# A change to a kernel

A Trainium2 kernel in Tile. Each change is traced through the code before it is run; then its result is given, and at the end why.

## The inputs

From the reference program:

~~~python
D_MODEL = 1024
BATCH = 1
SEQ = 256
DEPTH = 2
EPS = 1e-6
NEG_BIG = -1e30
CONV_A_WIDTH = D_MODEL
CONV_A_K = 3
ATTN_HEADS = 16
HEAD_DIM = 64
ATTN_WIDTH = ATTN_HEADS * HEAD_DIM
ROT_DIM = HEAD_DIM // 4
ROPE_THETA = 500000.0
DILATED_PATTERNS = ((128, 1), (512, 4), (2048, 16))
Q_BLOCK = 128
SSD_EXPAND = 2
SSD_WIDTH = SSD_EXPAND * D_MODEL
SSD_HEAD_DIM = 64
SSD_HEADS = SSD_WIDTH // SSD_HEAD_DIM
SSD_GROUPS = 4
SSD_STATE = 128
SSD_CONV_K = 5
SSD_CHUNK = 128
SSD_CONV_DIM = SSD_WIDTH + 2 * SSD_GROUPS * SSD_STATE
N_BRANCH = 3
D_FF = 4 * D_MODEL
IN_SIZES = (3 * CONV_A_WIDTH, 3 * ATTN_WIDTH, SSD_WIDTH, SSD_CONV_DIM, 2 * SSD_HEADS, N_BRANCH * D_MODEL)
D_IN_PROJ = 3 * CONV_A_WIDTH + 3 * ATTN_WIDTH + SSD_WIDTH + SSD_CONV_DIM + 2 * SSD_HEADS + N_BRANCH * D_MODEL
kernel_name = "hybrid_conv_dilattn_ssd_encoder"
_drawn_inputs = setup_inputs
def setup_inputs(seed: int = 0) -> dict:
    key = jax.random.key(seed)
    ks = jax.random.split(key, 20)
    f32 = jnp.float32
    nrm = lambda k, shape, scale: jax.random.normal(k, shape, f32) * scale
    x = jax.random.normal(ks[0], (BATCH, SEQ, D_MODEL), f32)
    offsets = jax.random.randint(ks[1], (BATCH, 1), 0, 1024, dtype=jnp.int32)
    positions = offsets + jnp.arange(SEQ, dtype=jnp.int32)[None, :]
    dt_init = jnp.exp(jax.random.uniform(ks[9], (DEPTH, 2, SSD_HEADS), f32, math.log(1e-3), math.log(1e-1)))
    return {
        "x": x,
        "positions": positions,
        "mix_norm_w": 1.0 + nrm(ks[2], (DEPTH, D_MODEL), 0.02),
        "w_in": nrm(ks[3], (DEPTH, D_MODEL, D_IN_PROJ), D_MODEL ** -0.5),
        "conv_a_w": nrm(ks[4], (DEPTH, CONV_A_K, CONV_A_WIDTH), CONV_A_K ** -0.5),
        "w_a_out": nrm(ks[5], (DEPTH, CONV_A_WIDTH, D_MODEL), CONV_A_WIDTH ** -0.5),
        "w_b_out": nrm(ks[6], (DEPTH, ATTN_WIDTH, D_MODEL), ATTN_WIDTH ** -0.5),
        "ssd_conv_w": nrm(ks[7], (DEPTH, SSD_CONV_K, SSD_CONV_DIM), SSD_CONV_K ** -0.5),
        "ssd_conv_b": nrm(ks[8], (DEPTH, SSD_CONV_DIM), 0.02),
        "ssd_a_log": jnp.log(jax.random.uniform(ks[10], (DEPTH, 2, SSD_HEADS), f32, 1.0, 16.0)),
        "ssd_dt_bias": dt_init + jnp.log(-jnp.expm1(-dt_init)),
        "ssd_d": 1.0 + nrm(ks[11], (DEPTH, SSD_HEADS), 0.02),
        "ssd_norm_w": 1.0 + nrm(ks[12], (DEPTH, SSD_WIDTH), 0.02),
        "w_c_out": nrm(ks[13], (DEPTH, SSD_WIDTH, D_MODEL), SSD_WIDTH ** -0.5),
        "w_o": nrm(ks[14], (DEPTH, D_MODEL, D_MODEL), D_MODEL ** -0.5),
        "mlp_norm_w": 1.0 + nrm(ks[15], (DEPTH, D_MODEL), 0.02),
        "w_ff1": nrm(ks[16], (DEPTH, D_MODEL, D_FF), D_MODEL ** -0.5),
        "w_ff2": nrm(ks[17], (DEPTH, D_FF, D_MODEL), D_FF ** -0.5),
        "final_norm_w": 1.0 + nrm(ks[18], (D_MODEL,), 0.02),
    }
def setup_inputs(seed=0):
    import zlib
    import numpy as np
    out = dict(_drawn_inputs(seed))
    spreads = {}
    factors = {'ssd_conv_b': 3.032, 'ssd_d': 8.0, 'ssd_norm_w': 4.662, 'final_norm_w': 2.91}
    for name, (base, spread) in spreads.items():
        noise = np.random.default_rng([zlib.crc32(name.encode()), seed]).standard_normal(out[name].shape)
        drawn = base * np.exp(spread * noise) if base else spread * noise
        out[name] = __import__('jax').numpy.asarray(drawn.astype(out[name].dtype))
    for name, factor in factors.items():
        out[name] = (out[name] * factor).astype(out[name].dtype)
    return out
~~~

## The kernel

This version passes the check below.

~~~python
import heapq
import math
from contextlib import ExitStack
import numpy as np
import concourse.bass as bass
import concourse.tile as tile
from concourse import mybir
from concourse._compat import with_exitstack
F32 = mybir.dt.float32
F32R = mybir.dt.float32r
I32 = mybir.dt.int32
AF = mybir.ActivationFunctionType
ALU = mybir.AluOpType
PSUM = bass.MemoryType.PSUM
P = 128
D = 1024
S = 256
DEPTH = 2
KT = 8
HEADS = 16
FF = 4 * D
EPS = 1e-6
C_MIXW, C_MLPW, C_CONVA, C_SCW, C_SCB, C_SNW, C_SD, C_DTB, C_ALOG, C_SGN = (
    0, 8, 16, 40, 160, 184, 200, 216, 217, 218)
NSMALL = 219
K_ID, K_CNT, K_TRI, K_MSK, K_SEL, K_INVF, K_ROT, K_ROTC, K_RSGN = (
    0, 128, 640, 1152, 1408, 1472, 1473, 1474, 1475)
NCONST = 1476
SWAP = [j + 8 if j < 8 else j - 8 if j < 16 else j for j in range(32)]
TWO_PI = 2.0 * math.pi
PRIO_W = 300
T2 = 5
ATT_DELAY = 5
SSD_EVERY = 3
Y_DELAY = 6
SSD_RESUME = 5
SSD_START = 4
GN_DELAY = 9, 9
GN_DELAY2 = 6, 5
MASK_PE = (0,)
def _bits(v, n):
    m, e = math.frexp(v)
    return math.ldexp(round(m * 2.0**n), e - n)
PI_1 = _bits(TWO_PI, 11)
PI_2 = _bits(TWO_PI - PI_1, 11)
PI_3 = TWO_PI - PI_1 - PI_2
class Slots:
    def __init__(self):
        self.now, self.seq, self.heap = 0, 0, []
    def launch(self, job, delay=0):
        heapq.heappush(self.heap, (self.now + delay, self.seq, job))
        self.seq += 1
    def tick(self):
        self.now += 1
        while self.heap and self.heap[0][0] <= self.now:
            _, seq, job = heapq.heappop(self.heap)
            d = next(job, None)
            if d is not None:
                heapq.heappush(self.heap, (self.now + max(d, 1), seq, job))
    def until(self, done):
        while not done():
            assert self.heap
            self.tick()
@with_exitstack
def trunk_kernel(ctx: ExitStack, tc: tile.TileContext, xT, pos, wst, wdt, small, fin, consts, out):
    nc = tc.nc
    PE, ACT, DVE, POOL = nc.tensor, nc.scalar, nc.vector, nc.gpsimd
    cpool = ctx.enter_context(tc.tile_pool(name="cpool", bufs=1))
    b8 = ctx.enter_context(tc.tile_pool(name="b8", bufs=10))
    wraw = ctx.enter_context(tc.tile_pool(name="wraw", bufs=5))
    wspl = ctx.enter_context(tc.tile_pool(name="wspl", bufs=3))
    tmp = ctx.enter_context(tc.tile_pool(name="tmp", bufs=1))
    psp = ctx.enter_context(tc.tile_pool(name="psp", bufs=1, space=PSUM))
    ctx.enter_context(tc.manual_schedule(engines={mybir.EngineType.PE}))
    x = cpool.tile([P, KT, S], F32, name="x")
    cst = cpool.tile([P, NCONST], F32, name="cst")
    sm = [cpool.tile([P, NSMALL], F32, name=f"sm{l}") for l in range(DEPTH)]
    finw = cpool.tile([P, KT], F32, name="finw")
    posi = cpool.tile([P, S], I32, name="posi")
    FIRST = 10**6
    with tc.high_priority(offset=FIRST):
        nc.scalar.dma_start(sm[0], small[0])
    for c2, rank in enumerate((0, 2, 4, 5)):
        with tc.high_priority(offset=FIRST - 10000 * rank):
            nc.sync.dma_start(x[:, 2 * c2 : 2 * c2 + 2, :], xT[:, 2 * c2 : 2 * c2 + 2, :])
    with tc.high_priority(offset=FIRST - 60000):
        nc.sync.dma_start(cst, consts)
    nc.gpsimd.dma_start(posi, pos.to_broadcast([P, S]))
    nc.gpsimd.dma_start(sm[1], small[1])
    nc.gpsimd.dma_start(finw, fin)
    ident = cst[:, K_ID : K_ID + 128]
    cntm = cst[:, K_CNT : K_CNT + 512].rearrange("p (q k) -> p q k", q=2)
    tri = cst[:, K_TRI : K_TRI + 512].rearrange("p (j l) -> p j l", j=4)
    ones = cpool.tile([P, 2], F32, name="ones")
    POOL.memset(ones, 1.0)
    epsc = cpool.tile([P, 1], F32, name="epsc")
    POOL.memset(epsc, EPS)
    sel = cpool.tile([P, 64], F32R, name="sel")
    identr = cpool.tile([P, P], F32R, name="identr")
    mskr = cpool.tile([P, 4, P], F32R, name="mskr")
    cosT = cpool.tile([P, S], F32, name="cosT")
    sinT = cpool.tile([P, S], F32, name="sinT")
    def constants():
        ACT.copy(sel, cst[:, K_SEL : K_SEL + 64])
        ACT.copy(identr, ident)
        for j in range(4):
            ACT.copy(mskr[:, j, :], cst[:, K_MSK + 128 * (j // 2) : K_MSK + 128 * (j // 2) + 128])
    def bank(tag, bufs):
        return psp.tile([P, 512], F32, name=tag, tag=tag, bufs=bufs)
    def mmbank():
        return bank("mm", 3)
    def big(name, dt=F32R):
        return b8.tile([P, 8, 256], dt, name=name, tag="b8")
    def t2k(name):
        return tmp.tile([P, 2, 256], F32, name=name, tag="t2", bufs=T2)
    def halves(ps):
        return ps.rearrange("p (h s) -> p h s", h=2)
    slots = Slots()
    tick = slots.tick
    class Stream:
        def __init__(self, l):
            self.l, self.i = l, 0
        def load(self, src):
            rank = {(0, 1): 1, (0, 2): 3}.get((self.l, self.i))
            with tc.high_priority(offset=FIRST - 10000 * rank if rank else PRIO_W):
                raw = wraw.tile([P, 1024], F32, name="raw")
                nc.sync.dma_start(raw, src)
            with tc.high_priority(offset=PRIO_W):
                wh = wspl.tile([P, 1024], F32R, name="wh")
                wl = wspl.tile([P, 1024], F32R, name="wl")
                n = 512 if rank else 1024
                for i in range(0, 1024, n):
                    split_to(wh[:, i : i + n], wl[:, i : i + n], raw[:, i : i + n])
            return wh, wl
        def next(self):
            p, h = divmod(self.i, 2)
            self.i += 1
            return self.load(wst[self.l, p][:, h * 1024 : h * 1024 + 1024])
    def split_to(dst_h, dst_l, src):
        ACT.copy(dst_h, src)
        DVE.tensor_tensor(dst_l, src, dst_h.bitcast(F32), ALU.subtract)
    def product(ps, w, r, first=True, last=True):
        wh, wl = (t.rearrange("p (k c) -> p k c", k=8) for t in w)
        rh, rl = r
        for kt in range(8):
            PE.matmul(ps, wh[:, kt, :], rh[:, kt, :], start=first and kt == 0, stop=False)
            PE.matmul(ps, wh[:, kt, :], rl[:, kt, :], start=False, stop=False)
            PE.matmul(ps, wl[:, kt, :], rh[:, kt, :], start=False, stop=last and kt == 7)
            if kt % 4 == 3:
                tick()
    def chunks(st, n, r, kbs=None):
        ps = mmbank()
        for h in range(n):
            if kbs is None:
                product(ps[:, h * 256 : h * 256 + 256], st.next(), r)
            else:
                for kb in range(kbs):
                    product(ps[:, h * 256 : h * 256 + 256], st.next(), r[kb], kb == 0, kb == kbs - 1)
        return halves(ps)[:, 0:n, :]
    GROUPS = [(0, 2), (2, 2), (4, 2), (6, 1), (7, 1)]
    class Squares:
        def __init__(self):
            self.acc = tmp.tile([P, 2, 256], F32, name="sqa", bufs=2)
            self.n = 0
            self.late = []
        def add(self, c, late=False):
            n = c.shape[1]
            if late:
                sq = t2k("sq")
                ACT.activation(sq[:, 0, :], c[:, 0, :], AF.Square)
                self.late.append(sq[:, 0, :])
                return
            if self.n == 0:
                assert n == 2
                ACT.activation(self.acc, c, AF.Square)
            else:
                sq = t2k("sq")
                ACT.activation(sq[:, 0:n, :], c, AF.Square)
                a = self.acc[:, 0:n, :]
                DVE.tensor_tensor(a, a, sq[:, 0:n, :], ALU.add)
            self.n += n
        def mean(self, n, sqrt):
            parts = [self.acc[:, h, :] for h in range(2)] + self.late
            if not self.late:
                DVE.tensor_tensor(parts[0], parts[0], parts[1], ALU.add)
                parts = parts[:1]
            ps = bank("pt", 1)
            for i, a in enumerate(parts):
                for t in range(2):
                    PE.matmul(ps[:, t : t + 1], a[:, t * 128 : t * 128 + 128], ones[:, 0:1],
                              start=i == 0 and t == 0, stop=i == len(parts) - 1, skip_group_check=True)
            ms = tmp.tile([P, 2], F32, name="ms", bufs=2)
            rs = tmp.tile([P, 2], F32, name="rs", bufs=2)
            if sqrt:
                ACT.activation(ms, ps[:, 0:2], AF.Sqrt, bias=epsc, scale=1.0 / n)
            else:
                DVE.tensor_scalar(ms, ps[:, 0:2], 1.0 / n, EPS, ALU.mult, ALU.add)
            DVE.reciprocal(rs, ms)
            return rs
    def bcast_tokens(rs):
        ps = bank("pt", 1)
        for t in range(2):
            PE.matmul(ps[:, t * 128 : t * 128 + 128], rs[:, t : t + 1].to_broadcast([P, P]), ident,
                      start=True, stop=True)
        return ps[:, 0:256]
    def scaled_split(dst, kt, wcol):
        h, lo = dst
        ACT.activation(h[:, kt, :], x[:, kt, :], AF.Copy, scale=wcol)
        DVE.scalar_tensor_tensor(lo[:, kt, :], x[:, kt, :], wcol, h[:, kt, :].bitcast(F32),
                                 ALU.mult, ALU.subtract)
    def rotary_tables():
        pf = tmp.tile([P, S], F32, name="pf", tag="rt0")
        DVE.tensor_copy(pf, posi)
        ang = tmp.tile([P, S], F32, name="ang", tag="rt1")
        DVE.tensor_scalar(ang, pf, cst[:, K_INVF : K_INVF + 1], None, ALU.mult)
        MAG = 1.5 * 2.0**23
        k = tmp.tile([P, S], F32, name="rk", tag="rt2")
        DVE.tensor_scalar(k, ang, 1.0 / TWO_PI, MAG, ALU.mult, ALU.add)
        DVE.tensor_scalar(k, k, MAG, None, ALU.subtract)
        kh = tmp.tile([P, S], F32, name="rkh", tag="rt3")
        MAG2 = MAG * 4096.0
        DVE.tensor_scalar(kh, k, MAG2, None, ALU.add)
        DVE.tensor_scalar(kh, kh, MAG2, None, ALU.subtract)
        kl = tmp.tile([P, S], F32, name="rkl", tag="rt0")
        DVE.tensor_tensor(kl, k, kh, ALU.subtract)
        for kk, c in ((kh, PI_1), (kl, PI_1), (kh, PI_2), (kl, PI_2), (k, PI_3)):
            DVE.scalar_tensor_tensor(ang, kk, -c, ang, ALU.mult, ALU.add)
        lim = 3.1415925
        DVE.tensor_scalar(ang, ang, lim, -lim, ALU.min, ALU.max)
        sn = tmp.tile([P, S], F32, name="sn", tag="rt2")
        ACT.activation(sn, ang, AF.Sin)
        DVE.tensor_scalar(sinT, sn, cst[:, K_RSGN : K_RSGN + 1], None, ALU.mult)
        DVE.scalar_tensor_tensor(ang, ang, -1.0, ang, ALU.mult, ALU.max)
        DVE.tensor_scalar(ang, ang, -1.0, math.pi / 2, ALU.mult, ALU.add)
        cs = tmp.tile([P, S], F32, name="cs", tag="rt3")
        ACT.activation(cs, ang, AF.Sin)
        DVE.tensor_scalar(cosT, cs, cst[:, K_ROT : K_ROT + 1], cst[:, K_ROTC : K_ROTC + 1], ALU.mult, ALU.add)
    def layer(l, xw, squares):
        prm = sm[l]
        def col(c):
            return prm[:, c : c + 1]
        st = Stream(l)
        done = set()
        uh, ul = u = big("uh"), big("ul")
        norm = {}
        def norm_job():
            norm["rs"] = rs = squares.mean(D, True)
            yield 3
            pn = bcast_tokens(rs)
            for kt in range(KT):
                uf = tmp.tile([P, S], F32, name="uf", tag="cacc", bufs=2)
                DVE.scalar_tensor_tensor(uf, x[:, kt, :], col(C_MIXW + kt), pn, ALU.mult, ALU.mult)
                split_to(uh[:, kt, :], ul[:, kt, :], uf)
            if l == 0:
                constants()
                rotary_tables()
            done.add("u")
        slots.launch(norm_job(), 3)
        v = big("v", F32)
        vv = v.rearrange("p a b -> p (a b)").rearrange("p (t c) -> p t c", t=2)
        for c in range(4):
            ps = mmbank()
            ws = st.next(), st.next()
            for t in range(2):
                o_ = ps[:, t * 256 : t * 256 + 256]
                us = slice(t * 128, t * 128 + 128)
                for kb, w in enumerate(ws):
                    wh, wl = (t_.rearrange("p (k c) -> p k c", k=4) for t_ in w)
                    for k in range(4):
                        kt = 4 * kb + k
                        PE.matmul(o_, xw[0][:, kt, us], wh[:, k, :], start=kt == 0, stop=False)
                        PE.matmul(o_, xw[0][:, kt, us], wl[:, k, :], start=False, stop=False)
                        PE.matmul(o_, xw[1][:, kt, us], wh[:, k, :], start=False, stop=kt == 7)
                    tick()
            for t in range(2):
                ACT.activation(vv[:, t, c * 256 : c * 256 + 256], ps[:, t * 256 : t * 256 + 256], AF.Copy,
                               scale=norm["rs"][:, t : t + 1])
        assert "u" in done
        ssd = {}
        def dt_job(ps):
            r_ = tmp.tile([P, S], F32, name="dt_r", tag="rt0")
            DVE.tensor_scalar(r_, ps, col(C_DTB), None, ALU.add)
            ab = tmp.tile([P, S], F32, name="dt_ab", tag="rt1")
            DVE.scalar_tensor_tensor(ab, r_, -1.0, r_, ALU.mult, ALU.max)
            ex = tmp.tile([P, S], F32, name="dt_ex", tag="rt2")
            ACT.activation(ex, ab, AF.Exp, scale=-1.0)
            zero = tmp.tile([P, 1], F32, name="zero")
            dtcol = tmp.tile([P, 1], F32, name="dtcol")
            DVE.tensor_scalar(zero, ab[:, 0:1], 0.0, None, ALU.min)
            ACT.activation(dtcol, col(C_ALOG), AF.Exp, bias=zero)
            DVE.tensor_tensor(dtcol, dtcol, col(C_SGN), ALU.mult)
            DVE.tensor_scalar(ab, ex, 2.0, None, ALU.add)
            rc = tmp.tile([P, S], F32, name="dt_rc", tag="rt3")
            DVE.reciprocal(rc, ab)
            DVE.tensor_tensor(ex, ex, rc, ALU.mult)
            w_ = tmp.tile([P, S], F32, name="dt_w", tag="rt1")
            DVE.tensor_tensor(w_, ex, ex, ALU.mult)
            pl = tmp.tile([P, S], F32, name="dt_p", tag="rt3")
            DVE.tensor_scalar(pl, w_, 1.0 / 15.0, None, ALU.mult)
            for c in (13.0, 11.0, 9.0, 7.0, 5.0, 3.0):
                DVE.scalar_tensor_tensor(pl, pl, 1.0 / c, w_, ALU.add, ALU.mult)
            DVE.scalar_tensor_tensor(pl, pl, 1.0, ex, ALU.add, ALU.mult)
            DVE.tensor_scalar(r_, r_, 0.0, None, ALU.max)
            DVE.scalar_tensor_tensor(pl, pl, 2.0, r_, ALU.mult, ALU.add)
            DVE.tensor_scalar(pl, pl, dtcol, None, ALU.mult)
            yield 16
            tp = bank("pt", 1)
            for t in range(2):
                PE.transpose(tp[:, t * 128 : t * 128 + 128], pl[:, t * 128 : t * 128 + 128], ident)
            tpv = tp[:, 0:256].rearrange("p (t c) -> p t c", t=2)
            dtt = tmp.tile([P, 2, 128], F32, name="dtt", tag="rt2")
            DVE.tensor_scalar(dtt[:, :, 0:64], tpv[:, :, 0:64], 1.18e-38, None, ALU.max)
            DVE.tensor_copy(dtt[:, :, 64:128], tpv[:, :, 64:128])
            lnd = tmp.tile([P, 2, 64], F32, name="lnd")
            ACT.activation(lnd, dtt[:, :, 0:64], AF.Ln)
            yield 6
            pc = bank("pt", 1)
            pcv = pc[:, 0:128].rearrange("p (t c) -> p t c", t=2)
            for t in range(2):
                for d in range(2):
                    PE.matmul(pcv[:, t, d * 32 : d * 32 + 32], tri[:, 2 * d + t, :],
                              dtt[:, t, 64 + d * 32 : 96 + d * 32], start=True, stop=True)
            bs = tmp.tile([P, 2, 64], F32, name="bs")
            DVE.tensor_tensor(bs, lnd, pcv, ALU.subtract)
            chr_ = tmp.tile([P, 2, 64], F32R, name="chr")
            ACT.copy(chr_, pcv)
            cum2 = tmp.tile([P, 2, 128], F32, name="cum2", tag="rt1")
            DVE.tensor_copy(cum2[:, :, 0:64], chr_.bitcast(F32))
            DVE.tensor_tensor(cum2[:, :, 64:128], pcv, chr_.bitcast(F32), ALU.subtract)
            yield 10
            tp = bank("pt", 1)
            for t in range(2):
                PE.transpose(tp[:, t * 128 : t * 128 + 128], cum2[:, t, :], ident)
            chl = tmp.tile([P, S], F32R, name="chl")
            ACT.copy(chl, tp[:, 0:256])
            ssd["bs"], ssd["chl"] = bs, chl
        ps = mmbank()[:, 0:256]
        product(ps, st.load(wdt[l]), u)
        slots.launch(dt_job(ps))
        xs = [big(f"xs{i}", F32) for i in range(2)]
        def xsr(ct):
            return xs[ct // 8][:, ct % 8, :]
        def conv5(raw, wct):
            acc = tmp.tile([P, S], F32, name="cacc", bufs=2)
            wc = C_SCW + 5 * wct
            DVE.tensor_scalar(acc, raw, col(wc + 2), col(C_SCB + wct), ALU.mult, ALU.add)
            for j in (0, 1, 3, 4):
                lo, hi = max(0, 2 - j), min(S, S + 2 - j)
                DVE.scalar_tensor_tensor(acc[:, lo:hi], raw[:, lo + j - 2 : hi + j - 2], col(wc + j),
                                         acc[:, lo:hi], ALU.mult, ALU.add)
            ACT.activation(raw, acc, AF.Silu)
        def ssd_pair(g, hp, xt, cb, ar):
            bs, chl = ssd["bs"], ssd["chl"]
            ct = 4 * g + hp
            av = []
            for j in range(2):
                h = 2 * ct + j
                fb = bank("fb", 2)
                PE.matmul(fb[:, 0:256], sel[:, h : h + 1].to_broadcast([P, P]), chl, start=True, stop=True)
                PE.matmul(fb[:, 256:512], sel[:, 32 + h : 33 + h].to_broadcast([P, P]), chl,
                          start=False, stop=True, skip_group_check=True)
                a = ar[(2 * ct + j) % len(ar)]
                av.append(a)
                ACT.activation(a[:, 128:256], fb[:, 128:256], AF.Exp, bias=bs[:, 0, h : h + 1])
                ACT.activation(a[:, 256:384], fb[:, 256:384], AF.Exp, bias=bs[:, 1, 32 + h : 33 + h])
                lg = tmp.tile([P, 512], F32, name="lg", bufs=2)
                if j in MASK_PE:
                    yield 2
                    PE.matmul(fb, identr, mskr.rearrange("p j l -> p (j l)"), start=False, stop=True,
                              skip_group_check=True)
                for d in range(2):
                    for t in range(2):
                        q = slice((2 * d + t) * 128, (2 * d + t) * 128 + 128)
                        b = bs[:, t, 32 * d + h : 32 * d + h + 1]
                        if j in MASK_PE:
                            ACT.activation(lg[:, q], fb[:, q], AF.Exp, bias=b)
                        else:
                            DVE.scalar_tensor_tensor(lg[:, q], fb[:, q], b,
                                                     cst[:, K_MSK + 128 * d : K_MSK + 128 * d + 128],
                                                     ALU.add, ALU.add)
                if j not in MASK_PE:
                    ACT.activation(lg, lg, AF.Exp)
                DVE.tensor_tensor(a.rearrange("p (q l) -> p q l", q=4)[:, 0::3, :],
                                  lg[:, 0:256].rearrange("p (q l) -> p q l", q=2),
                                  lg[:, 256:512].rearrange("p (q l) -> p q l", q=2), ALU.add)
                DVE.tensor_tensor(a, a, cb, ALU.mult)
            yield Y_DELAY
            py = bank("oy", 1)
            for t in range(2):
                for j in range(2):
                    PE.matmul(py[j * 64 : j * 64 + 64, 0:256],
                              xt[:, t, hp * 128 + j * 64 : hp * 128 + j * 64 + 64],
                              av[j][:, t * 256 : t * 256 + 256], start=t == 0, stop=t == 1)
            xv = xsr(ct)
            DVE.scalar_tensor_tensor(xv, xv, col(C_SD + ct), py[:, 0:256], ALU.mult, ALU.add)
            done.add(("y", ct))
        def ssd_job():
            ar4 = big("ar", F32).rearrange("p (b c) s -> p b (c s)", b=4)
            ar2 = tmp.tile([P, 2, 512], F32, name="ar2")
            ar = [ar4[:, i, :] for i in range(4)] + [ar2[:, i, :] for i in range(2)]
            for g in range(4):
                bc = bcs[g]
                xt = tmp.tile([P, 2, 512], F32, name="xt", bufs=2)
                cb = tmp.tile([P, 512], F32, name="cb", bufs=2)
                for t in range(2):
                    tx = bank("pt", 1)
                    for j in range(4):
                        PE.transpose(tx[:, j * 128 : j * 128 + 128],
                                     xsr(4 * g + j)[:, t * 128 : 128 + t * 128], ident)
                    ACT.copy(xt[:, t, :], tx)
                    if t == 0:
                        pb = bank("s", 1)
                        for i in range(2):
                            PE.matmul(pb[:, i * 256 : i * 256 + 256], bc[:, 0, i * 128 : i * 128 + 128],
                                      bc[:, 1, :], start=True, stop=True)
                        ACT.copy(cb, pb)
                        yield 1
                for hp in range(4):
                    while "qk" in done and ("att", SSD_RESUME) not in done:
                        yield 1
                    slots.launch(ssd_pair(g, hp, xt, cb, ar), 1)
                    yield SSD_EVERY
        bcs = []
        ah, al = big("ah"), big("al")
        for g in range(4):
            bc = tmp.tile([P, 2, 256], F32, name="bc", bufs=4)
            bcs.append(bc)
            ACT.copy(bc, chunks(st, 2, u))
            conv5(bc[:, 0, :], 16 + g)
            conv5(bc[:, 1, :], 20 + g)
            av = []
            for q in range(2):
                t_ = t2k("ca")
                ACT.copy(t_, chunks(st, 2, u))
                av.append(t_)
                c0 = 4 * g + 2 * q
                ACT.copy(xs[c0 // 8][:, c0 % 8 : c0 % 8 + 2, :], chunks(st, 2, u))
                for h in range(2):
                    conv5(xsr(c0 + h), c0 + h)
            bgt, ca = av
            cx = t2k("cx")
            DVE.tensor_tensor(cx, chunks(st, 2, u), ca, ALU.mult)
            for h in range(2):
                wc = C_CONVA + 3 * (2 * g + h)
                DVE.tensor_scalar(ca[:, h, :], cx[:, h, :], col(wc + 1), None, ALU.mult)
                DVE.scalar_tensor_tensor(ca[:, h, 1:S], cx[:, h, 0 : S - 1], col(wc), ca[:, h, 1:S],
                                         ALU.mult, ALU.add)
                DVE.scalar_tensor_tensor(ca[:, h, 0 : S - 1], cx[:, h, 1:S], col(wc + 2), ca[:, h, 0 : S - 1],
                                         ALU.mult, ALU.add)
            DVE.tensor_tensor(ca, ca, bgt, ALU.mult)
            split_to(ah[:, 2 * g : 2 * g + 2, :], al[:, 2 * g : 2 * g + 2, :], ca)
        slots.launch(ssd_job(), SSD_START)
        mix = big("mix", F32)
        bh, bl = big("bh"), big("bl")
        def gate(dst):
            ACT.activation(dst, chunks(st, 2, u), AF.Tanh, scale=0.5)
        def gated(r):
            th = [None] * 5
            for c2 in range(-1, 4):
                if c2 < 3:
                    th[c2 + 1] = t2k("th")
                    gate(th[c2 + 1])
                if c2 >= 0:
                    yield c2, th[c2], chunks(st, 2, r)
        for c2, th, y in gated((ah, al)):
            DVE.scalar_tensor_tensor(mix[:, 2 * c2 : 2 * c2 + 2, :], th, 1.0, y, ALU.add, ALU.mult)
        scr = big("scr", F32).rearrange("p (b c) s -> p b c s", b=4)
        def attention(c, qk):
            scs, prts = [], []
            for j in range(2):
                rows = slice(j * 64, j * 64 + 64)
                sp = bank("s", 1)
                for t in range(2):
                    PE.matmul(sp[:, t * 256 : t * 256 + 256], qk[rows, 0, t * 128 : t * 128 + 128],
                              qk[rows, 1, :], start=True, stop=True)
                sc = scr[:, (2 * c + j) % 4]
                scs.append(sc)
                mx = tmp.tile([P, 2], F32, name="mx", bufs=4)
                den = tmp.tile([P, 2], F32, name="den", bufs=4)
                rden = tmp.tile([P, 2], F32, name="rden", bufs=4)
                for t in range(2):
                    DVE.tensor_tensor_reduce(sc[:, t, :], sp[:, t * 256 : t * 256 + 256], cntm[:, t, :],
                                             1.0, -3.0e38, ALU.add, ALU.max, mx[:, t : t + 1])
                DVE.tensor_scalar(mx, mx, -0.125, None, ALU.mult)
                for t in range(2):
                    ACT.activation(sc[:, t, :], sc[:, t, :], AF.Exp, bias=mx[:, t : t + 1], scale=0.125,
                                   accum_out=den[:, t : t + 1])
                DVE.reciprocal(rden, den)
                for t in range(2):
                    ACT.activation(sc[:, t, :], sc[:, t, :], AF.Copy, scale=rden[:, t : t + 1])
                if j == 0:
                    yield 2
            yield 3
            for j in range(2):
                tp = bank("pt", 1)
                for kb in range(2):
                    for t in range(2):
                        PE.transpose(tp[:, kb * 256 + t * 128 : kb * 256 + t * 128 + 128],
                                     scs[j][:, t, kb * 128 : kb * 128 + 128], ident)
                prt = tmp.tile([P, 512], F32, name="prt", bufs=3)
                prts.append(prt)
                ACT.copy(prt, tp)
                yield 2 + j
            po = bank("oy", 1)
            for kb in range(2):
                for j in range(2):
                    hd = 2 * c + j
                    PE.matmul(po[j * 64 : j * 64 + 64, 0:256], vv[:, kb, hd * 64 : hd * 64 + 64],
                              prts[j][:, kb * 256 : kb * 256 + 256], start=kb == 0, stop=kb == 1)
            ACT.copy(bh[:, c, :], po[:, 0:256])
            DVE.tensor_tensor(bl[:, c, :], po[:, 0:256], bh[:, c, :].bitcast(F32), ALU.subtract)
            done.add(("att", c))
            if c == 7:
                done.add("attention")
        done.add("qk")
        cosb = cosT.unsqueeze(1).to_broadcast([P, 2, 256])
        sinb = sinT.unsqueeze(1).to_broadcast([P, 2, 256])
        for c in range(8):
            psv = chunks(st, 2, u)
            qk = tmp.tile([P, 2, 256], F32, name="qk", bufs=2)
            sw = t2k("sw")
            DVE.tensor_tensor(qk, psv, cosb, ALU.mult)
            DVE.stream_shuffle(sw, psv, SWAP)
            DVE.tensor_tensor(sw, sw, sinb, ALU.mult)
            DVE.tensor_tensor(qk, qk, sw, ALU.add)
            slots.launch(attention(c, qk), ATT_DELAY)
        gb = big("gb", F32)
        for c2 in range(4):
            gate(gb[:, 2 * c2 : 2 * c2 + 2, :])
        slots.until(lambda: "attention" in done)
        for c2 in range(4):
            th, m = (t_[:, 2 * c2 : 2 * c2 + 2, :] for t_ in (gb, mix))
            DVE.scalar_tensor_tensor(th, th, 1.0, chunks(st, 2, (bh, bl)), ALU.add, ALU.mult)
            DVE.tensor_tensor(m, m, th, ALU.add)
        ch = [big(f"ch{i}") for i in range(2)]
        cl = [big(f"cl{i}") for i in range(2)]
        def group_norm(g, xg, sq):
            last = g == 3
            with tc.high_priority(offset=2 * PRIO_W if last else 0):
                rs = sq.mean(512, True)
            yield GN_DELAY2[last]
            with tc.high_priority(offset=2 * PRIO_W if last else 0):
                pn = bcast_tokens(rs)
                for j in range(4):
                    ct = 4 * g + j
                    xv = xg[:, j, :]
                    DVE.scalar_tensor_tensor(xv, xv, col(C_SNW + ct), pn, ALU.mult, ALU.mult)
                    split_to(ch[ct // 8][:, ct % 8, :], cl[ct // 8][:, ct % 8, :], xv)
            done.add(("norm", g))
        for g in range(4):
            xg = xs[g // 2][:, (4 * g) % 8 : (4 * g) % 8 + 4, :]
            sq = Squares()
            for q in range(2):
                sz = t2k("sz")
                ACT.activation(sz, chunks(st, 2, u), AF.Silu)
                slots.until(lambda: ("y", 4 * g + 2 * q + 1) in done and ("y", 4 * g + 2 * q) in done)
                xq = xg[:, 2 * q : 2 * q + 2, :]
                DVE.tensor_tensor(xq, xq, sz, ALU.mult)
                sq.add(xq)
            slots.launch(group_norm(g, xg, sq), GN_DELAY[g == 3])
        gc = big("gc", F32)
        for c2 in range(4):
            gate(gc[:, 2 * c2 : 2 * c2 + 2, :])
        slots.until(lambda: ("norm", 3) in done)
        mh, ml = big("mh"), big("ml")
        for c0, n in GROUPS:
            y = chunks(st, n, [(ch[0], cl[0]), (ch[1], cl[1])], 2)
            sl = slice(c0, c0 + n)
            DVE.scalar_tensor_tensor(gc[:, sl, :], gc[:, sl, :], 1.0, y, ALU.add, ALU.mult)
            m = mix[:, sl, :]
            DVE.tensor_tensor(m, m, gc[:, sl, :], ALU.add)
            ACT.mul(mh[:, sl, :], m, 0.5)
            DVE.scalar_tensor_tensor(ml[:, sl, :], m, 0.5, mh[:, sl, :].bitcast(F32), ALU.mult, ALU.subtract)
        xm = big("xh"), big("xl")
        sq = Squares()
        for c0, n in GROUPS:
            y = chunks(st, n, (mh, ml))
            xv = x[:, c0 : c0 + n, :]
            DVE.tensor_tensor(xv, xv, y, ALU.add)
            for kt in range(c0, c0 + n):
                scaled_split(xm, kt, col(C_MLPW + kt))
            sq.add(xv)
        r2 = tmp.tile([P, S], F32, name="r2", tag="rt0")
        def mlp_norm():
            rs = sq.mean(D, False)
            yield 3
            ACT.copy(r2, bcast_tokens(rs))
            done.add("r2")
        slots.launch(mlp_norm(), 4)
        sh = [big(f"sh{i}") for i in range(4)]
        sl_ = [big(f"sl{i}") for i in range(4)]
        for c2 in range(16):
            y = chunks(st, 2, xm)
            r1 = t2k("r1")
            ACT.activation(r1, y, AF.Relu)
            hs = sh[c2 // 4][:, (2 * c2) % 8 : (2 * c2) % 8 + 2, :]
            ls = sl_[c2 // 4][:, (2 * c2) % 8 : (2 * c2) % 8 + 2, :]
            ACT.activation(hs, r1, AF.Square)
            DVE.tensor_tensor(r1, r1, r1, ALU.mult)
            DVE.tensor_tensor(ls, r1, hs.bitcast(F32), ALU.subtract)
        assert "r2" in done
        nxt = (big("xwh"), big("xwl")) if l + 1 < DEPTH else None
        squares = Squares()
        for c0, n in GROUPS:
            y = chunks(st, n, list(zip(sh, sl_)), 4)
            t2 = t2k("t2")[:, 0:n, :]
            DVE.tensor_tensor(t2, y, r2.unsqueeze(1).to_broadcast([P, n, 256]), ALU.mult)
            xv = x[:, c0 : c0 + n, :]
            DVE.tensor_tensor(xv, xv, t2, ALU.add)
            if nxt:
                for kt in range(c0, c0 + n):
                    scaled_split(nxt, kt, sm[l + 1][:, C_MIXW + kt : C_MIXW + kt + 1])
            squares.add(xv, late=nxt is None and c0 == 7)
            if c0 == 4:
                load_sqrt(squares.acc[:, 0, 0:1])
        return nxt, squares
    warm = cpool.tile([P, 1], F32, name="warm")
    def load_sqrt(a):
        ACT.activation(warm, a, AF.Sqrt)
    load_sqrt(epsc)
    xw = big("xwh"), big("xwl")
    squares = Squares()
    for c2 in range(4):
        for kt in (2 * c2, 2 * c2 + 1):
            scaled_split(xw, kt, sm[0][:, C_MIXW + kt : C_MIXW + kt + 1])
        squares.add(x[:, 2 * c2 : 2 * c2 + 2, :])
    for l in range(DEPTH):
        xw, squares = layer(l, xw, squares)
    pn = bcast_tokens(squares.mean(D, True))
    for kt in range(KT):
        DVE.scalar_tensor_tensor(x[:, kt, :], x[:, kt, :], finw[:, kt : kt + 1], pn, ALU.mult, ALU.mult)
        if kt % 2:
            eng = nc.sync if kt % 4 == 1 else nc.scalar
            eng.dma_start(out[:, kt - 1 : kt + 1, :], x[:, kt - 1 : kt + 1, :])
def _blocks(w):
    k, n = w.shape
    return w.reshape(k // 1024, 8, P, n // P, P).transpose(3, 0, 2, 1, 4)
def _weight_stream(w_in, w_a, w_b, w_c, w_o, w1, w2):
    seq = []
    oa, oq, oz, ox, og = 0, 3072, 6144, 8192, 11328
    inb = {o: _blocks(w_in[:, o : o + n])[:, 0] for o, n in
           ((oa, 3072), (oq, 2048), (oz, 2048), (ox, 3072), (og, 3072))}
    wv = w_in[:, oq + 2048 : oq + 3072].reshape(2, 4, P, 4, 256).transpose(3, 0, 2, 1, 4)
    for c in range(4):
        seq += [wv[c, 0], wv[c, 1]]
    xb, ab = inb[ox], inb[oa]
    for g in range(4):
        seq += [xb[16 + g], xb[20 + g], ab[2 * g], ab[2 * g + 1]]
        seq += [xb[4 * g], xb[4 * g + 1], ab[8 + 2 * g], ab[9 + 2 * g]]
        seq += [xb[4 * g + 2], xb[4 * g + 3], ab[16 + 2 * g], ab[17 + 2 * g]]
    def branch(gi, w):
        wb = _blocks(w)
        for c in range(-1, 4):
            if c < 3:
                seq.extend([inb[og][8 * gi + 2 * c + 2], inb[og][8 * gi + 2 * c + 3]])
            if c >= 0:
                seq.extend([wb[2 * c, 0], wb[2 * c + 1, 0]])
    branch(0, w_a)
    for c in range(8):
        seq += [inb[oq][c], inb[oq][8 + c]]
    seq += list(inb[og][8:16]) + list(_blocks(w_b)[:, 0])
    seq += list(inb[oz]) + list(inb[og][16:24])
    for w in (w_c, w_o, w1, w2):
        wb = _blocks(w)
        for c in range(wb.shape[0]):
            seq += list(wb[c])
    n = len(seq)
    out = np.empty((n // 2, P, 2, 1024), np.float32)
    for i, b in enumerate(seq):
        out[i // 2, :, i % 2, :] = b.reshape(P, 1024)
    return out.reshape(n // 2, P, 2048)
def _constants():
    c = np.zeros((P, NCONST), np.float32)
    i = np.arange(P)
    c[:, K_ID : K_ID + 128] = np.eye(P)
    q = np.arange(S)[:, None]
    k = np.arange(S)[None, :]
    cnt = (np.abs(q - k) <= 64).astype(np.int64) + (q % 4 == k % 4) + (q % 16 == k % 16)
    lg = np.where(cnt > 0, 8.0 * np.log(np.maximum(cnt, 1)), -1e30).astype(np.float32)
    c[:, K_CNT : K_CNT + 512] = lg.reshape(2, P, S).transpose(1, 0, 2).reshape(P, 512)
    t, l = i[:, None], i[None, :]
    for j, m in enumerate((-(t > l).astype(np.float32), t <= l, t >= l, -(t < l).astype(np.float32))):
        c[:, K_TRI + 128 * j : K_TRI + 128 * j + 128] = m
    c[:, K_MSK : K_MSK + 128] = np.where(l >= t, 0.0, -1e30)
    c[:, K_MSK + 128 : K_MSK + 256] = np.where(l <= t, 0.0, -1e30)
    c[:, K_SEL : K_SEL + 64] = np.concatenate([np.eye(64), np.eye(64)])
    inv = np.array([1.0, 0.1939227432012558, 0.03760603070259094, 0.007292664609849453, 0.0014142135623842478,
                    0.00027424818836152554, 5.3182957344688475e-05, 1.0313385246263351e-05], np.float32)
    d = i % 64
    rot = d < 16
    c[:, K_INVF] = np.where(rot, inv[d % 8], 0.0)
    c[:, K_ROT] = rot
    c[:, K_ROTC] = ~rot
    c[:, K_RSGN] = np.where(d < 8, -1.0, np.where(rot, 1.0, 0.0))
    return c
def _cm(v):
    return np.moveaxis(v.reshape(v.shape[:-1] + (-1, P)), -1, 0)
def kernel(**inputs):
    import concourse.bacc as bacc
    from concourse.bass_utils import run_bass_kernel_spmd
    a = {k: np.asarray(v) for k, v in inputs.items()}
    wst = np.stack([
        _weight_stream(a["w_in"][l], a["w_a_out"][l], a["w_b_out"][l], a["w_c_out"][l], a["w_o"][l],
                       a["w_ff1"][l], a["w_ff2"][l]) for l in range(DEPTH)])
    dtw = a["w_in"][:, :, 11264:11328]
    dtw = np.concatenate([dtw, dtw], axis=2)
    wdt = np.stack([_blocks(dtw[l])[0, 0].reshape(P, 1024) for l in range(DEPTH)])
    small = np.zeros((DEPTH, P, NSMALL), np.float32)
    for l in range(DEPTH):
        s = small[l]
        s[:, C_MIXW : C_MIXW + 8] = _cm(a["mix_norm_w"][l])
        s[:, C_MLPW : C_MLPW + 8] = _cm(a["mlp_norm_w"][l])
        s[:, C_CONVA : C_CONVA + 24] = _cm(a["conv_a_w"][l]).transpose(0, 2, 1).reshape(P, 24)
        s[:, C_SCW : C_SCW + 120] = _cm(a["ssd_conv_w"][l]).transpose(0, 2, 1).reshape(P, 120)
        s[:, C_SCB : C_SCB + 24] = _cm(a["ssd_conv_b"][l])
        s[:, C_SNW : C_SNW + 16] = _cm(a["ssd_norm_w"][l])
        s[:, C_SD : C_SD + 16] = _cm(np.repeat(a["ssd_d"][l], 64))
        s[:, C_DTB] = np.tile(a["ssd_dt_bias"][l].reshape(64), 2)
        s[64:, C_ALOG] = a["ssd_a_log"][l].reshape(64)
        s[:64, C_SGN] = 1.0
        s[64:, C_SGN] = -1.0
    fin = np.ascontiguousarray(_cm(a["final_norm_w"]))
    xT = np.ascontiguousarray(a["x"][0].T.reshape(KT, P, S).transpose(1, 0, 2))
    pos = np.ascontiguousarray(a["positions"].reshape(1, S))
    feeds = [("xT", xT), ("pos", pos), ("wst", wst), ("wdt", wdt), ("small", small), ("fin", fin),
             ("consts", _constants())]
    nc = bacc.Bacc("TRN2", target_bir_lowering=False, num_devices=1)
    arrays, args = {}, []
    for name, arr in feeds:
        arr = np.ascontiguousarray(arr)
        arrays[f"in_{name}_dram"] = arr
        args.append(nc.dram_tensor(f"in_{name}_dram", arr.shape, mybir.dt.from_np(arr.dtype),
                                   kind="ExternalInput").ap())
    args.append(nc.dram_tensor("out_0_dram", (P, KT, S), F32, kind="ExternalOutput").ap())
    with tile.TileContext(nc) as tc:
        trunk_kernel(tc, *args)
    r = run_bass_kernel_spmd(nc, [arrays], core_ids=[0])
    o = np.asarray(r.results[0]["out_0_dram"]).reshape(P, KT, S)
    return np.ascontiguousarray(o.transpose(2, 1, 0).reshape(1, S, D))
~~~

## The check

Each version is built for the chip and then run in the instruction-level simulator with its race detector on. The run must end, and the outputs must be finite and agree with the reference within bounds. A version can fail by a data race, a semaphore race, a deadlock, NaN or inf, wrong values, a read of memory that it has not written, or a refusal by the build. The simulator fills memory that was never written with NaN and refuses most reads of bytes that still belong to an earlier tile. Tile gives a tile its slot at its first write; tiles of one tag take their slots in the order in which the code first writes them, while other ready work may be reordered; a deadlock over slots is found when the kernel is built.

## Change 1, to the kernel above

~~~diff
--- before.py
+++ after.py
@@ -139,13 +139,15 @@
     def split_to(dst_h, dst_l, src):
         ACT.copy(dst_h, src)
         DVE.tensor_tensor(dst_l, src, dst_h.bitcast(F32), ALU.subtract)
-    def product(ps, w, r, first=True, last=True):
+    def product(ps, w, r, kts=range(8), first=True, last=True):
         wh, wl = (t.rearrange("p (k c) -> p k c", k=8) for t in w)
         rh, rl = r
-        for kt in range(8):
-            PE.matmul(ps, wh[:, kt, :], rh[:, kt, :], start=first and kt == 0, stop=False)
-            PE.matmul(ps, wh[:, kt, :], rl[:, kt, :], start=False, stop=False)
-            PE.matmul(ps, wl[:, kt, :], rh[:, kt, :], start=False, stop=last and kt == 7)
+        for kt in kts:
+            PE.matmul(ps, wh[:, kt, :], rh[:, kt, :], start=first and kt == kts[0], stop=False,
+                      skip_group_check=True)
+            PE.matmul(ps, wh[:, kt, :], rl[:, kt, :], start=False, stop=False, skip_group_check=True)
+            PE.matmul(ps, wl[:, kt, :], rh[:, kt, :], start=False, stop=last and kt == kts[-1],
+                      skip_group_check=True)
             if kt % 4 == 3:
                 tick()
     def chunks(st, n, r, kbs=None):
@@ -155,8 +157,28 @@
                 product(ps[:, h * 256 : h * 256 + 256], st.next(), r)
             else:
                 for kb in range(kbs):
-                    product(ps[:, h * 256 : h * 256 + 256], st.next(), r[kb], kb == 0, kb == kbs - 1)
+                    product(ps[:, h * 256 : h * 256 + 256], st.next(), r[kb], range(8), kb == 0, kb == kbs - 1)
         return halves(ps)[:, 0:n, :]
+    def wide(st, r, sink):
+        rows = sum(h.shape[1] for h, _ in r)
+        for c in range(2):
+            ps = [mmbank(), mmbank()]
+            for i in range(rows // 2):
+                wh, wl = (t_.rearrange("p (k c) -> p k c", k=2) for t_ in st.next())
+                for t in range(2):
+                    us = slice(t * 128, t * 128 + 128)
+                    for k in range(2):
+                        kt = 2 * i + k
+                        rh, rl = (t_[:, kt % 8, us] for t_ in r[kt // 8])
+                        PE.matmul(ps[t], rh, wh[:, k, :], start=kt == 0, stop=False)
+                        PE.matmul(ps[t], rh, wl[:, k, :], start=False, stop=False)
+                        PE.matmul(ps[t], rl, wh[:, k, :], start=False, stop=kt == rows - 1)
+                    if i == rows // 2 - 1:
+                        sink(t, c, ps[t])
+                    tick()
+    def half(tile_, t, c):
+        v_ = tile_.rearrange("p a b -> p (a b)").rearrange("p (t c) -> p t c", t=2)
+        return v_[:, t, c * 512 : c * 512 + 512]
     GROUPS = [(0, 2), (2, 2), (4, 2), (6, 1), (7, 1)]
     class Squares:
         def __init__(self):
@@ -258,23 +280,10 @@
         slots.launch(norm_job(), 3)
         v = big("v", F32)
         vv = v.rearrange("p a b -> p (a b)").rearrange("p (t c) -> p t c", t=2)
-        for c in range(4):
-            ps = mmbank()
-            ws = st.next(), st.next()
-            for t in range(2):
-                o_ = ps[:, t * 256 : t * 256 + 256]
-                us = slice(t * 128, t * 128 + 128)
-                for kb, w in enumerate(ws):
-                    wh, wl = (t_.rearrange("p (k c) -> p k c", k=4) for t_ in w)
-                    for k in range(4):
-                        kt = 4 * kb + k
-                        PE.matmul(o_, xw[0][:, kt, us], wh[:, k, :], start=kt == 0, stop=False)
-                        PE.matmul(o_, xw[0][:, kt, us], wl[:, k, :], start=False, stop=False)
-                        PE.matmul(o_, xw[1][:, kt, us], wh[:, k, :], start=False, stop=kt == 7)
-                    tick()
-            for t in range(2):
-                ACT.activation(vv[:, t, c * 256 : c * 256 + 256], ps[:, t * 256 : t * 256 + 256], AF.Copy,
-                               scale=norm["rs"][:, t : t + 1])
+        def v_sink(t, c, ps):
+            slots.until(lambda: "rs" in norm)
+            ACT.activation(half(v, t, c), ps, AF.Copy, scale=norm["rs"][:, t : t + 1])
+        wide(st, [xw], v_sink)
         assert "u" in done
         ssd = {}
         def dt_job(ps):
@@ -451,19 +460,13 @@
             split_to(ah[:, 2 * g : 2 * g + 2, :], al[:, 2 * g : 2 * g + 2, :], ca)
         slots.launch(ssd_job(), SSD_START)
         mix = big("mix", F32)
+        def gate(dst):
+            wide(st, [u], lambda t, c, ps: ACT.activation(half(dst, t, c), ps, AF.Tanh, scale=0.5))
+        ga = big("ga", F32)
+        gate(ga)
+        wide(st, [(ah, al)], lambda t, c, ps: DVE.scalar_tensor_tensor(
+            half(mix, t, c), half(ga, t, c), 1.0, ps, ALU.add, ALU.mult))
         bh, bl = big("bh"), big("bl")
-        def gate(dst):
-            ACT.activation(dst, chunks(st, 2, u), AF.Tanh, scale=0.5)
-        def gated(r):
-            th = [None] * 5
-            for c2 in range(-1, 4):
-                if c2 < 3:
-                    th[c2 + 1] = t2k("th")
-                    gate(th[c2 + 1])
-                if c2 >= 0:
-                    yield c2, th[c2], chunks(st, 2, r)
-        for c2, th, y in gated((ah, al)):
-            DVE.scalar_tensor_tensor(mix[:, 2 * c2 : 2 * c2 + 2, :], th, 1.0, y, ALU.add, ALU.mult)
         scr = big("scr", F32).rearrange("p (b c) s -> p b c s", b=4)
         def attention(c, qk):
             scs, prts = [], []
@@ -524,14 +527,16 @@
             DVE.tensor_tensor(sw, sw, sinb, ALU.mult)
             DVE.tensor_tensor(qk, qk, sw, ALU.add)
             slots.launch(attention(c, qk), ATT_DELAY)
+        def gated_add(g_):
+            def sink(t, c, ps):
+                th, m = half(g_, t, c), half(mix, t, c)
+                DVE.scalar_tensor_tensor(th, th, 1.0, ps, ALU.add, ALU.mult)
+                DVE.tensor_tensor(m, m, th, ALU.add)
+            return sink
         gb = big("gb", F32)
-        for c2 in range(4):
-            gate(gb[:, 2 * c2 : 2 * c2 + 2, :])
+        gate(gb)
         slots.until(lambda: "attention" in done)
-        for c2 in range(4):
-            th, m = (t_[:, 2 * c2 : 2 * c2 + 2, :] for t_ in (gb, mix))
-            DVE.scalar_tensor_tensor(th, th, 1.0, chunks(st, 2, (bh, bl)), ALU.add, ALU.mult)
-            DVE.tensor_tensor(m, m, th, ALU.add)
+        wide(st, [(bh, bl)], gated_add(gb))
         ch = [big(f"ch{i}") for i in range(2)]
         cl = [big(f"cl{i}") for i in range(2)]
         def group_norm(g, xg, sq):
@@ -559,22 +564,43 @@
                 sq.add(xq)
             slots.launch(group_norm(g, xg, sq), GN_DELAY[g == 3])
         gc = big("gc", F32)
-        for c2 in range(4):
-            gate(gc[:, 2 * c2 : 2 * c2 + 2, :])
+        gate(gc)
         slots.until(lambda: ("norm", 3) in done)
         mh, ml = big("mh"), big("ml")
-        for c0, n in GROUPS:
-            y = chunks(st, n, [(ch[0], cl[0]), (ch[1], cl[1])], 2)
-            sl = slice(c0, c0 + n)
-            DVE.scalar_tensor_tensor(gc[:, sl, :], gc[:, sl, :], 1.0, y, ALU.add, ALU.mult)
-            m = mix[:, sl, :]
-            DVE.tensor_tensor(m, m, gc[:, sl, :], ALU.add)
-            ACT.mul(mh[:, sl, :], m, 0.5)
-            DVE.scalar_tensor_tensor(ml[:, sl, :], m, 0.5, mh[:, sl, :].bitcast(F32), ALU.mult, ALU.subtract)
+        mixv = mix.rearrange("p a b -> p (a b)").rearrange("p (t c) -> p t c", t=2)
+        def turn(kt, n):
+            tp = bank("pt", 1)
+            for k in range(n):
+                for t in range(2):
+                    PE.transpose(tp[:, k * 256 + t * 128 : k * 256 + t * 128 + 128],
+                                 mixv[:, t, (kt + k) * 128 : (kt + k) * 128 + 128], ident)
+            tv = halves(tp)[:, 0:n, :]
+            ACT.mul(mh[:, kt : kt + n, :], tv, 0.5)
+            DVE.scalar_tensor_tensor(ml[:, kt : kt + n, :], tv, 0.5, mh[:, kt : kt + n, :].bitcast(F32),
+                                     ALU.mult, ALU.subtract)
+        def turn_job(c):
+            for k in range(2):
+                turn(4 * c + 2 * k, 2)
+                yield 1
+            done.add(("mix", c))
+        add_c = gated_add(gc)
+        def c_sink(t, c, ps):
+            add_c(t, c, ps)
+            if t == 1 and c == 0:
+                slots.launch(turn_job(0), 2)
+        wide(st, [(ch[0], cl[0]), (ch[1], cl[1])], c_sink)
         xm = big("xh"), big("xl")
         sq = Squares()
+        head = [st.next(), st.next()]
+        first = mmbank()
+        for h in range(2):
+            product(first[:, h * 256 : h * 256 + 256], head[h], (mh, ml), range(0, 4), h == 0, False)
+        turn(4, 2)
+        turn(6, 2)
+        for h in range(2):
+            product(first[:, h * 256 : h * 256 + 256], head[h], (mh, ml), range(4, 8), False, True)
         for c0, n in GROUPS:
-            y = chunks(st, n, (mh, ml))
+            y = chunks(st, n, (mh, ml)) if c0 else halves(first)
             xv = x[:, c0 : c0 + n, :]
             DVE.tensor_tensor(xv, xv, y, ALU.add)
             for kt in range(c0, c0 + n):
@@ -635,32 +661,26 @@
 def _blocks(w):
     k, n = w.shape
     return w.reshape(k // 1024, 8, P, n // P, P).transpose(3, 0, 2, 1, 4)
+def _wide(w):
+    k = w.shape[0]
+    return list(w.reshape(k // 256, 2, P, 2, 512).transpose(3, 0, 2, 1, 4).reshape(k // 128, P, 1024))
 def _weight_stream(w_in, w_a, w_b, w_c, w_o, w1, w2):
     seq = []
     oa, oq, oz, ox, og = 0, 3072, 6144, 8192, 11328
     inb = {o: _blocks(w_in[:, o : o + n])[:, 0] for o, n in
-           ((oa, 3072), (oq, 2048), (oz, 2048), (ox, 3072), (og, 3072))}
-    wv = w_in[:, oq + 2048 : oq + 3072].reshape(2, 4, P, 4, 256).transpose(3, 0, 2, 1, 4)
-    for c in range(4):
-        seq += [wv[c, 0], wv[c, 1]]
+           ((oa, 3072), (oq, 2048), (oz, 2048), (ox, 3072))}
     xb, ab = inb[ox], inb[oa]
+    seq += _wide(w_in[:, oq + 2048 : oq + 3072])
     for g in range(4):
         seq += [xb[16 + g], xb[20 + g], ab[2 * g], ab[2 * g + 1]]
         seq += [xb[4 * g], xb[4 * g + 1], ab[8 + 2 * g], ab[9 + 2 * g]]
         seq += [xb[4 * g + 2], xb[4 * g + 3], ab[16 + 2 * g], ab[17 + 2 * g]]
-    def branch(gi, w):
-        wb = _blocks(w)
-        for c in range(-1, 4):
-            if c < 3:
-                seq.extend([inb[og][8 * gi + 2 * c + 2], inb[og][8 * gi + 2 * c + 3]])
-            if c >= 0:
-                seq.extend([wb[2 * c, 0], wb[2 * c + 1, 0]])
-    branch(0, w_a)
+    seq += _wide(w_in[:, og : og + 1024]) + _wide(w_a)
     for c in range(8):
         seq += [inb[oq][c], inb[oq][8 + c]]
-    seq += list(inb[og][8:16]) + list(_blocks(w_b)[:, 0])
-    seq += list(inb[oz]) + list(inb[og][16:24])
-    for w in (w_c, w_o, w1, w2):
+    seq += _wide(w_in[:, og + 1024 : og + 2048]) + _wide(w_b)
+    seq += list(inb[oz]) + _wide(w_in[:, og + 2048 : og + 3072]) + _wide(w_c)
+    for w in (w_o, w1, w2):
         wb = _blocks(w)
         for c in range(wb.shape[0]):
             seq += list(wb[c])
~~~

### Trace

1. The hunks in order.
 - `product`: gains `kts`, and `skip_group_check` on its matmuls; PSUM "mm" banks.
 - `chunks`: passes `range(8)`.
 - New `wide`: token-major products, two "mm" banks per half `c`, 512 columns each, one tick per (i, t). New `half`: a [P, 512] view of a big tile.
 - v: `wide` with `v_sink` replaces the four-chunk loop.
 - Branch a: new big tile `ga`; `gate` fills a whole big tile; `mix` is written from `ga`; the `th` tiles in "t2" go.
 - Branch b: `gate(gb)` and `wide(..., gated_add(gb))`.
 - Branch c: `gate(gc)`, `wide` over 16 rows, `turn`/`turn_job` transposing `mix` through "pt" into `mh`, `ml`.
 - w_o: `head`, `first`, a bank accumulated in two halves.
 - Host: `_wide` and a reordered stream.

2. `product`. The old positional call is now `range(8), kb == 0, kb == kbs - 1`, which fits the new signature. `product(ps, st.load(wdt[l]), u)` uses defaults. `kts[0]` is 0 or 4 and `kts[-1]` 3 or 7, so start and stop land as intended. Consistent.

3. `wide` operands. Stationary `rh` is [128, 128] F32R, moving `wh[:, k, :]` is [128, 512] F32R, and the output is [128, 512] F32, one 2 KiB bank: within the 512-column limit. Host: `_wide` gives axes (c, kblock, P, 2, 512), so block c*(k//256)+i holds rows 256i+128k+p and columns 512c onward. The kernel takes c outer, i inner, kt = 2i+k. For w_c, k//256 = 8 and rows = 16, i = 0..7: 16 blocks. The stream order v, conv groups, gate a, w_a, qk, gate b, w_b, z, gate c, w_c, w_o matches the kernel's calls.

4. v. `norm_job` is launched with delay 3, so `rs` exists at tick 3 and `u` at tick 6; the first sink comes after tick 6 and the assert after tick 16. On slots, xwh, xwl, uh, ul and v make five. The removed loop had no explicit waits. Fine.

5. Branch a slots, tag "b8", bufs=10. Live at `ga`'s first write: uh, ul, v, xs0, xs1, ah, al, ar (first written by the SSD pair around tick 6 after launch) = 8, `ga` the ninth, `mix` the tenth. xwh and xwl ended with v. It fits exactly. After `wide` over (ah, al), the tiles ah, al and `ga` are released: 7 live.

6. qk phase. Attention writes scr, bh and bl, giving uh, ul, v, xs0, xs1, ar, mix, scr, bh, bl = 10. Then `gb` is the eleventh. Question: which tile releases its slot before `gb`'s first write, and does PE reach that point? uh and ul are read by this gate and by z and gate c. xs0 and xs1 go on to the norm. mix, bh and bl are still to be used. Only scr, v or ar remain.

7. ar. The loop `while "qk" in done and ("att", SSD_RESUME) not in done` holds the SSD job. Branch a lasts 16 + 16 = 32 ticks, and SSD needs about 4 × 13 ticks from tick 4, so it is paused with about half its pairs left. Let T be the tick count when chunk c = 7 of qk ends. A chunk is 4 ticks, so attention 5 is launched at T−8 and ends at T−8+5+2+3+2+3 = T+7. SSD resumes about T+8 with roughly eight pairs at 3 ticks each. ar is live far past T+12.

8. scr and v. Attention 7 is launched at T with delay 5: scores j=0 at T+5, j=1 at T+7, transposes of `scs[0]` at T+10, of `scs[1]` at T+12, `po` at T+15. scr's last read is the transposes at T+12; v's last read is at T+15. So no b8 slot frees until PE has issued the T+12 transposes.

9. PE under the new gate. `manual_schedule(engines={PE})` keeps PE in code order. `gate(gb)` runs `wide`: c = 0 takes banks A and B and ticks T+1 to T+8; the sinks for t = 0 and t = 1 are traced before ticks T+7 and T+8. Those ACT writes are `gb`'s first writes and cannot start without a slot, so A and B stay held. For c = 1, `ps = [mmbank(), mmbank()]`: i = 0, t = 0 writes the third bank, C, freed by qk chunk 7's DVE reads, then tick T+9. Next, i = 0, t = 1 writes a fourth "mm" tile with only `bank("mm", 3)`. It needs A, whose reader is `ACT.activation(half(gb, 0, 0), ps, Tanh)`, which needs a b8 slot.

10. Cycle: the matmul after T+9 waits for bank A; A waits for the Tanh into `gb`; that waits for scr's slot; scr's release waits for PE transposes traced at T+12, later in PE order than the waiting matmul. Could PE pass it? Its order is manual, and matmuls complete in program order, as the Trainium skill's TensorE page says.

11. Test against the old code. There each gate chunk took one bank and 4 ticks: three chunks use A, B, C through T+12, and the fourth bank is asked for only after tick T+12 has issued the `scs[1]` transposes. So the same eleventh tile fit with no tick to spare. The count agrees with a passing original, and `wide` moves the fourth bank request to just after T+9, three ticks too soon.

12. Could the qk tile stall alter this? qk has bufs=2; chunk 7's tile needs attention 5's second score at T−1. That is already issued, so C does get freed. It changes nothing in the cycle.

13. Rest, briefly. In `first`, only h = 0 starts; h = 1 finds its bits cleared by that start and overwrites, and the later halves accumulate, so the PSUM flags hold. `head` holds two of three `wspl` slots. `turn` reads `mix` after the matching `gated_add` writes by tile dependencies. `turn_job(0)` with delay 2 runs inside the 16 ticks of c = 1, so kt 0..3 of `mh` are written before `first` reads them.

14. Weighing. The arithmetic in the diff appears sound. The slot cycle at `gate(gb)` in layer 0 is independent of timing, since it follows from PE code order, three banks and ten slots. The expected failure is a deadlock found when the kernel is built.

Verdict before the run: it deadlocks (chance of passing: 6 in 100).

### Result

The version deadlocked.

~~~text
DeadlockException: Deadlock detected!
Tile gb_3616 (needed by I-3755, InstActivation from kernel.py::464) is waiting for a slot of tag 'b8' of pool 'b8' (bufs=10); all of that tag's slots are held by ar_2201, bh_2773, bl_2774, mix_2161, scr_2775, uh_130, ul_131, v_132, xs0_395, xs1_396.
Tile wh_3922 (needed by I-3924, InstTensorCopy from kernel.py::140) is waiting for a slot of tag 'wh' (without tag= or offset=, a tile's tag is its name) of pool 'wspl' (bufs=3); all of that tag's slots are held by wh_3795, wh_3826, wh_3884.
Tile mm_3792 (needed by I-3811, InstMatmult from kernel.py::173) is waiting for a slot of tag 'mm' (without tag= or offset=, a tile's tag is its name) of pool 'psp' (bufs=3); all of that tag's slots are held by mm_3617, mm_3618, mm_3791.
Tile raw_4141 (needed by I-4142, InstDMACopy from kernel.py::127) is waiting for a slot of tag 'raw' (without tag= or offset=, a tile's tag is its name) of pool 'wraw' (bufs=5); all of that tag's slots are held by raw_3920, raw_3955, raw_4017, raw_4047, raw_4091.
If the tiles on a line above must be live at the same time, raise bufs= for their tag or give some of them another tag.
  line 755, in kernel: with tile.TileContext(nc) as tc:
~~~

## Trying a fix

Steps 9 and 10 found this fault: gb_3616 waits for a 'b8' slot among ten held, while mm_3792 waits behind mm_3617, mm_3618 and mm_3791. The repair can put attention 7's last scr transposes before the fourth bank request; SBUF need not grow.

~~~diff
--- before.py
+++ after.py
@@ -535,4 +535,5 @@
             return sink
         gb = big("gb", F32)
+        slots.until(lambda: ("att", 5) in done)
         gate(gb)
         slots.until(lambda: "attention" in done)
~~~

Attention 5 ends at T+7, so the first half of the gate covers T+8 to T+15 and bank A is requested again only after T+16. The transposes at T+12 and `po` at T+15 then precede it, and scr and v can free slots. At `gc`, ar has ended, so the nine others leave room; `mh` and `ml` come later still. The remaining risk is a fault in code the build had not reached. Chance of passing: 87 in 100.

The patched version passed the check.

The run passed, so the slot cycle is gone and no second fault showed; the patched version was not run on a chip. The patch cures the fault and keeps every wide product, but gives up the gate's matmuls during ticks T+1 to T+7. By the printed ticks `("att", 4)`, done at T+3, would also put the T+12 transposes before the fourth bank request; no run tested it.

## Why change 1 failed

The rule is that, where `manual_schedule` keeps PE in code order, an instruction must not wait for a slot whose release rests on a PE instruction traced behind a matmul that needs the bank it holds. It comes from the code: the message shows waits and holders, not PE's order. Before the change each gate chunk took one bank and four ticks, so the fourth request came after T+12.

On a chip. The build stops while the instructions are being ordered, so no program exists and nothing reaches a chip.

The trace in hindsight. The forecast was right. Steps 6 and 8 to 10 decided it, and the message shows their holders and waits, though not their ticks. The ticks recount: 8 for half `c = 0`, T+9 before the fourth bank, T+12 and T+15 for the last reads of `scr` and `v`.

Step 7 rounds its count: its "roughly eight pairs" are exactly seven. Launches fall at ticks 5, 8, 11, 14, 18, 21, 24, 27 and 31 of the 32, so nine are out. `ar` still outlives T+12.

The instructions of steps 3 and 13 were not run in the failing version; the patched version keeps them and passed, which settles their doubts for the simulator. The trace named no second fault.

To carry over. When a change makes one call hold more PSUM banks or reach its next bank in fewer ticks, count the live tiles of the tag its sink writes, and check that the PE instruction freeing a slot is issued before the matmul that needs the bank the sink still holds.
